# A change to a kernel

A Trainium2 kernel in Tile. Each change is traced through the code before it is run; then its result is given, and at the end why.

## The inputs

From the reference program:

~~~python
D_MODEL = 1024
BATCH = 1
SEQ = 2048
DEPTH = 1
HEAD_DIM = 64
MIX_WIDTH = D_MODEL
ATTN_WIDTH = MIX_WIDTH // 2
ATTN_Q_HEADS = ATTN_WIDTH // HEAD_DIM
ATTN_KV_HEADS = 2
KV_WIDTH = ATTN_KV_HEADS * HEAD_DIM
WINDOW = 128
ATTN_BLOCK = 128
RWKV_WIDTH = MIX_WIDTH // 4
RWKV_HEADS = RWKV_WIDTH // HEAD_DIM
DECAY_LORA = 64
ICLR_LORA = 64
RWKV_LN_EPS = 64e-5
GLA_VAL_WIDTH = MIX_WIDTH // 4
GLA_HEADS = 4
GLA_VAL_DIM = GLA_VAL_WIDTH // GLA_HEADS
GLA_KEY_WIDTH = GLA_VAL_WIDTH // 2
GLA_KEY_DIM = GLA_KEY_WIDTH // GLA_HEADS
GLA_GATE_LORA = 16
GLA_GATE_NORMALIZER = 16.0
GLA_CHUNK = 64
IN_SPLITS = (ATTN_WIDTH, KV_WIDTH, KV_WIDTH, ATTN_WIDTH,
             3 * RWKV_WIDTH, RWKV_WIDTH,
             GLA_KEY_WIDTH, GLA_KEY_WIDTH, GLA_VAL_WIDTH, GLA_VAL_WIDTH)
IN_WIDTH = 2 * ATTN_WIDTH + 2 * KV_WIDTH + 4 * RWKV_WIDTH + 2 * GLA_KEY_WIDTH + 2 * GLA_VAL_WIDTH
NORM_EPS = 1e-6
CHUNK = 64
Q_BLOCK = 128
EPS = 1e-6
N_HEADS_A = 8
N_KV_A = 2
N_IDX_HEADS = 8
def setup_inputs(seed=0):
    out = dict(first_inputs(seed))
    for name, value in second_inputs(seed + 1).items():
        if name != "x":
            out[name + "_2"] = value
    return out
def setup_inputs(seed=0):
    import zlib
    import numpy as np
    out = dict(_drawn_inputs(seed))
    spreads = {}
    factors = {'norm_post': 3.296,
     'attn_sinks': 8.0,
     'rwkv_mu_w': 8.0,
     'rwkv_mu_a': 2.94,
     'rwkv_w1': 3.865,
     'rwkv_w2': 3.975,
     'rwkv_a0': 6.757,
     'rwkv_k_k': 8.0,
     'rwkv_k_a': 4.717,
     'rwkv_ln_w': 5.855,
     'rwkv_ln_b': 8.0,
     'gla_gk_b': 5.833,
     'gla_norm_w': 5.874,
     'norm_g_2': 6.221,
     'merge_bias_2': 8.0,
     'q_norm_g_2': 8.0,
     'k_norm_g_2': 8.0}
    for name, (base, spread) in spreads.items():
        noise = np.random.default_rng([zlib.crc32(name.encode()), seed]).standard_normal(out[name].shape)
        drawn = base * np.exp(spread * noise) if base else spread * noise
        out[name] = __import__('jax').numpy.asarray(drawn.astype(out[name].dtype))
    for name, factor in factors.items():
        out[name] = (out[name] * factor).astype(out[name].dtype)
    return out
~~~

## The kernel

This version passes the check below. Parts that the changes do not touch are left out, as marked.

~~~python
import heapq
import math
from contextlib import ExitStack
import concourse.bass as bass
import concourse.tile as tile
from concourse import mybir
F32 = mybir.dt.float32
F32R = mybir.dt.float32r
BF16 = mybir.dt.bfloat16
I32 = mybir.dt.int32
U16 = mybir.dt.uint16
U8 = mybir.dt.uint8
# ... lines 13 to 18 left out
D = 1024
KT = D // 128
NQ = 4
QT = T // NQ
# ... lines 23 to 29 left out
WB, WQ = 2, 3
# ... lines 31 to 44 left out
class Op:
    __slots__ = ("eng", "name", "args", "kw", "preds", "succs", "cost", "start", "end", "more", "ways", "kind", "port")
class Plan:
    BASE = 16512
    SBUF = 53200
    def __init__(self, tc, ctx):
# ... lines 51 to 53 left out
        self.pitch = {}
# ... lines 55 to 59 left out
        self.bank_names = {b.name: i for i, b in enumerate(self.banks)}
# ... lines 61 to 66 left out
    def dram_tensor(self, *a, **k):
        return self.nc.dram_tensor(*a, **k)
    def tile_pool(self, name, bufs=1, top=False):
# ... lines 70 to 92 left out
    def place(self, a, n, dtype):
        key = (a, n, dtype)
        if key not in self.places:
            t = self.nc.alloc_sbuf_tensor_at("arena", [128, n // 4], dtype, offset=self.BASE + a).ap()
            self.places[key] = t
            self.start[t.tensor.name] = a
        return self.places[key]
# ... lines 100 to 108 left out
    def region(self, ap):
        name = ap.tensor.name
        key = (name, ap.offset, tuple(map(tuple, ap.ap)), str(ap.dtype))
        r = self.memo.get(key)
        if r is None:
            r = self.memo[key] = self.find(name, ap)
        return r
    def find(self, name, ap):
        dims = [tuple(d) for d in ap.ap]
        if name in self.pitch:
            pitch = self.pitch[name]
            r0, c0 = divmod(ap.offset, pitch)
            r1, c1 = r0, c0
            for st, n in dims:
                if st % pitch == 0:
                    r1 += st // pitch * (n - 1)
                else:
                    c1 += st * (n - 1)
            return ("dram", [(name, 0)], r0, r1 + 1, c0, c1 + 1)
# ... lines 128 to 130 left out
        pitch, np_ = dims[0]
        p0, off = divmod(ap.offset, pitch)
# ... lines 133 to 139 left out
        for i, (st, n) in enumerate(free):
# ... lines 141 to 150 left out
    def record(self, eng, name, args, kw):
# ... lines 152 to 158 left out
        o.kind = kind(name, reads) if eng == "tensor" else None
# ... lines 160 to 162 left out
        for aps, w in ((reads, False), (writes, True)):
            for ap in aps:
                r = self.region(ap)
                if r is not None:
# ... lines 167 to 169 left out
    def touch(self, o, i, r, write, name):
        space, keys, p0, p1, c0, c1 = r
        exclusive = write or space == "psum"
        for k in keys:
            key = (space, k)
            rec = self.used.get(key)
            if rec is None:
                self.used[key] = [(i, p0, p1, c0, c1, exclusive, name)]
                continue
            out = []
            for e in rec:
                j, q0, q1, d0, d1, w, was = e
                if q0 < p1 and p0 < q1 and (space != "dram" or d0 < c1 and c0 < d1):
                    if (exclusive or w) and j != i:
                        o.preds[j] = o.preds.get(j, False) or w
                        if space == "psum" and not (d0 < c1 and c0 < d1) or name != was:
                            o.more.add(j)
                    if exclusive and p0 <= q0 and q1 <= p1 and (space != "dram" or c0 <= d0 and d1 <= c1):
                        continue
                out.append(e)
            e = (i, p0, p1, c0, c1, exclusive, name)
            if e not in out:
                out.append(e)
            self.used[key] = out
    def walk(self, first, arcs, rank, take):
# ... lines 195 to 199 left out
        self.kind = None
# ... lines 201 to 207 left out
        while count < len(ops):
# ... lines 209 to 218 left out
            if e == "tensor" and ops[i].kind != self.kind:
                i = self.alike(i, avail[e], rank)
            elif e in self.held and self.until(ops[i], e, t) > t + WAIT:
                i = self.aside(i, avail[e], rank, done, e, t)
                if i is None:
# ... lines 224 to 226 left out
            if later is not None:
# ... lines 228 to 255 left out
    def alike(self, i, heap, rank):
        seen = [(-rank[i], i)]
        while heap and len(seen) < LOOK and -heap[0][0] > rank[i] - NEAR:
            x = heapq.heappop(heap)
            seen.append(x)
            if self.ops[x[1]].kind == self.kind:
                break
        best = seen.pop() if self.ops[seen[-1][1]].kind == self.kind else seen.pop(0)
# ... lines 264 to 266 left out
    def forward(self, rank, goal):
        ops = self.ops
        end, seq, dma = [0.0] * len(ops), [], [0.0]
        def take(i, e, t, now, avail, done):
# ... lines 271 to 289 left out
            else:
# ... lines 291 to 293 left out
                if e == "tensor":
                    if o.kind != self.kind:
                        now[e] = o.end = o.end + SWITCH
                    self.kind = o.kind
# ... lines 298 to 302 left out
    def backward(self, end):
# ... lines 304 to 308 left out
        def take(i, e, t, now, avail, done):
# ... lines 310 to 314 left out
            else:
# ... lines 316 to 318 left out
                if e == "tensor":
                    if o.kind != self.kind:
                        now[e] = tail[i] = tail[i] + SWITCH
                    self.kind = o.kind
# ... lines 323 to 327 left out
    def order(self):
        ops = self.ops
        for i, o in enumerate(ops):
# ... lines 331 to 337 left out
        for k in range(PASSES):
# ... lines 339 to 342 left out
            if best is None or total < best[0]:
# ... lines 344 to 363 left out
class Engine:
    def __init__(self, plan, name):
        self.plan, self.eng = plan, name
    def __getattr__(self, name):
        def call(*args, **kw):
            self.plan.record(self.eng, name, args, kw)
        return call
class Pool:
    def __init__(self, plan, bufs, top):
        self.plan, self.bufs, self.top, self.rings = plan, bufs, top, {}
    def __enter__(self):
        return self
    def __exit__(self, *exc):
        for slots, _ in self.rings.values():
            for s in slots:
                self.plan.give(*s)
    def reserve(self, **tags):
        for tag, (bufs, size) in tags.items():
            self.rings[tag] = [[self.plan.take(size, self.top) for _ in range(bufs)], 0]
    def tile(self, shape, dtype, name=None, tag=None, bufs=None):
# ... lines 384 to 388 left out
        if tag not in self.rings:
            self.rings[tag] = [[self.plan.take(n * size, self.top) for _ in range(bufs or self.bufs)], 0]
# ... lines 391 to 394 left out
        ap = self.plan.place(a, room, F32R if dtype == F32R else F32)[0:shape[0], 0:-(-n * size // 4)]
# ... lines 396 to 401 left out
    def same(self, ap, tag):
        r = self.rings[tag]
        t = self.plan.place(*r[0][r[1] % len(r[0])], F32)
        return bass.AP(tensor=t.tensor, offset=ap.offset, ap=ap.ap)
def is_ap(x):
    return hasattr(x, "tensor") and hasattr(x, "ap")
def operands(name, args, kw):
    reads, writes = [], []
    for i, x in enumerate(args):
# ... lines 411 to 418 left out
def others(eng, name, args, kw, reads, writes):
    if eng in ("tensor", "sync") or len(writes) != 1:
        return []
    if width(writes[0]) < 64:
        if name == "tensor_scalar" and eng != "scalar" and kw.get("op1") and all(x.dtype == F32 and x.space != PSUM for x in reads + writes):
# ... lines 424 to 428 left out
    if name in TT or name == "tensor_tensor" and kw.get("op") in TT.values():
# ... lines 430 to 435 left out
    if name == "activation" and args[2] in (AF.Copy, AF.Identity):
        scale, bias = kw.get("scale", 1.0), kw.get("bias")
    elif name == "tensor_copy":
        pass
    elif name == "tensor_scalar" and kw.get("op0") == OP.mult and (args[3] is None or args[3] == 0.0 and kw.get("op1") == OP.add):
# ... lines 441 to 448 left out
    if eng != "vector":
        if bias is not None:
# ... lines 451 to 455 left out
    if eng != "gpsimd" and onchip and bias is None:
        ways.append(("gpsimd", "tensor_scalar", (out, args[1], scale, 0.0), {"op0": OP.mult, "op1": OP.add}))
    return ways
PAIRS = {"tensor_tensor", "tensor_add", "tensor_sub", "tensor_mul", "scalar_tensor_tensor", "tensor_tensor_scan",
         "copy_predicated", "tensor_tensor_reduce"}
def port(name, reads):
    if name not in PAIRS:
        return False
    return all(reads[i].space != PSUM for i in (0, -1 if name == "scalar_tensor_tensor" else 1))
def kind(name, reads):
    if name == "transpose":
        return "transpose"
    return reads[0].dtype == F32R, reads[0].shape[0] == 128
def width(ap):
    n = 1
    for d in list(ap.shape)[1:]:
        n *= d
    return n
def price(eng, name, args, kw, reads, writes):
    out = writes[0]
    n = max([width(out)] + [width(r) for r in reads])
    psum = any(r.space == PSUM for r in reads)
    column = any(width(r) == 1 for r in reads) and width(out) > 0
    if eng == "sync":
        return list(out.shape)[0] * width(out) * ITEM[out.dtype] / 360.0
    if eng == "tensor":
        m, n = width(reads[0]), width(out)
        if name == "transpose":
            return 0.84 * max(m, n) + 2.5
        return 2 * max(0.835 * n, 0.835 * m) + 2.5 if reads[0].dtype == F32 else max(0.417 * n, 0.835 * m) + 13
    if eng == "scalar":
        extra = 93 * ((len(writes) > 1) + sum(is_ap(kw.get(k)) for k in ("scale", "bias")))
        return 0.833 * width(reads[0]) + (51 if psum else 94) + extra
    if eng == "gpsimd":
        if kw.get("op") == OP.pow:
            return 300 + 165 * n
        if name == "scalar_tensor_tensor":
            return 80 + 1.42 * n
        if name == "tensor_scalar":
            return (152 + n if kw.get("op1") else 91 + 3.5 * n) + 115 * (len(reads) - 1)
        return {"memset": 40 + 0.83 * n, "iota": 100 + 1.75 * n, "tensor_copy": 100 + 3.5 * n}.get(name, 100 + 2.2 * n)
    if name == "memset":
        return 10 + 0.5 * n
    fast = name in ("tensor_scalar", "tensor_copy") and not psum and len(writes) == 1 or all(ITEM[r.dtype] == 2 for r in reads + writes[:1] if width(r) > 1) \
        and name.startswith("tensor_") and len(writes) == 1 and name != "tensor_tensor_scan"
    if n == 1:
        return 129 if name == "tensor_scalar" and len(reads) > 1 else 118 if name == "scalar_tensor_tensor" else 70
    if name == "tensor_tensor_scan":
        return 69 + 2.2 * n
    if out.shape[0] < 128 and len(reads) > 1:
        return 1.04 * n + 160
    return (0.52 if fast else 1.04) * n + 69 + (61 if column else 0)
LAG = {"tensor": {"vector": 198, "scalar": 198, "gpsimd": 240, "tensor": 0},
       "vector": {"tensor": 135, "scalar": 112, "gpsimd": 160, "vector": 127},
       "scalar": {"tensor": 155, "vector": 135, "gpsimd": 182, "scalar": 150},
       "gpsimd": {"tensor": 115, "vector": 95, "scalar": 90, "gpsimd": 96}}
def lag(a, b, data):
    if a.eng == b.eng and not data:
        return 0.0
    if a.eng == "sync":
        return 900.0
    if b.eng == "sync":
        return 100.0
    return LAG[a.eng][b.eng]
def dram(ap, offset, pattern):
    return bass.AP(tensor=ap.tensor, offset=ap.offset + offset, ap=pattern)
class Kern:
    def __init__(self, tc, A, ctx):
        self.tc = self.nc = self.plan = Plan(tc, ctx)
        self.A = A
        self.const = self.plan.tile_pool("const")
        self.wp = self.plan.tile_pool("wp", WB)
        self.qp = self.plan.tile_pool("qp", 2)
        self.st = self.plan.tile_pool("st", 2)
        self.const.reserve(ident=(1, 512), few=(1, 64), cols=(1, 448), hmb=(1, 64), cos=(1, 512), sin=(1, 512),
                           hps=(1, 64), rcnt=(1, 256))
        self.st.reserve(hss=(2, 64), hr=(2, 64), oss=(2, 64), orr=(2, 64), ht=(3, 2112), stg=(3, 2048), hx=(2, 4288))
# ... lines 533 to 538 stand in the diff
        ap = self.A[name] if name in self.A else self.nc.dram_tensor("scr_" + name, shape, F32, kind="Internal").ap()
        self.plan.pitch[ap.tensor.name] = pitch or shape[-1]
        return ap
    def bank(self, tag, bufs=None):
        return self.plan.bank(tag, bufs)
    def copy(self, out, in_, scale=None, eng=None):
        if eng is None:
            self.alt ^= 1
            eng = "a" if self.alt else "v"
        if eng == "a":
            self.nc.scalar.activation(out, in_, AF.Copy, scale=1.0 if scale is None else scale)
        elif scale is None:
            self.nc.vector.tensor_copy(out, in_)
        else:
            self.nc.vector.tensor_scalar(out, in_, scale, None, op0=OP.mult)
    def pool(self, op, out, a, b):
        op = {"add": OP.add, "sub": OP.subtract, "mul": OP.mult}[op]
        self.nc.gpsimd.tensor_tensor(out, a, b, op=op)
    def tt(self, op, out, a, b, pool):
        op = {"add": OP.add, "sub": OP.subtract, "mul": OP.mult}[op]
        (self.nc.gpsimd if pool else self.nc.vector).tensor_tensor(out, a, b, op=op)
    def sub(self, out, a, b, pool):
        self.pool('sub', out, a, b) if pool else self.nc.vector.tensor_sub(out, a, b)
    def rsqrt(self, out, in_):
        self.nc.gpsimd.tensor_tensor(out, in_, self.mhalf[:in_.shape[0], :1].to_broadcast(list(in_.shape)), op=OP.pow)
    def setup(self):
        nc, A, const = self.nc, self.A, self.const
        self.ident = const.tile([128, 128], F32, name="ident")
        nc.gpsimd.iota(self.ident, pattern=[[1, 128]], base=0, channel_multiplier=-1,
                       allow_small_or_imprecise_dtypes=True)
        nc.vector.tensor_scalar(self.ident, self.ident, 0.0, None, op0=OP.is_equal)
        few = const.tile([128, 3], F32, name="few")
        self.ones1, self.mhalf, self.zero = (few[:, i:i + 1] for i in range(3))
        nc.vector.memset(self.zero, 0.0)
        nc.vector.memset(self.ones1, 1.0)
        nc.vector.memset(self.mhalf, -0.5)
        rows = [("norm_pre", A["norm_pre"], 8), ("ada_b", A["ada_b"], 24),
                ("mu_w", A["rwkv_mu_w"], 8), ("mu_a", A["rwkv_mu_a"], 8),
                ("norm_g_2", A["norm_g_2"], 8), ("merge_bias", A["merge_bias_2"], 16),
                ("mu_rkv", A["rwkv_mu_rkv"], 6), ("w0", A["rwkv_w0"], 2), ("a0", A["rwkv_a0"], 2),
                ("k_k", A["rwkv_k_k"], 2), ("k_a", A["rwkv_k_a"], 2), ("r_k", A["rwkv_r_k"], 2),
                ("ln_w", A["rwkv_ln_w"], 2), ("ln_b", A["rwkv_ln_b"], 2), ("gk_b", A["gla_gk_b"], 1),
                ("pool_scale", A["pool_scale_2"], 4), ("gla_nw", A["gla_norm_w"], 1)]
        n = sum(r[2] for r in rows)
        sp = self.x0
        rt = sp.tile([128, 128], F32, name="rt")
        o = 0
        self.col = {}
        for name, ap, k in rows:
            if name == "gla_nw":
                for s in range(2):
                    nc.sync.dma_start(rt[o:o + 1, 64 * s:64 * s + 64],
                                      dram(ap, 0, [[64, 1], [1, 64]]))
            else:
                nc.sync.dma_start(rt[o:o + k, :], dram(ap, 0, [[128, k], [1, 128]]))
            self.col[name] = o
            o += k
        p = self.bank("d", ND)
        nc.tensor.transpose(p[:, :n], rt[:n, :], self.ident[:n, :n])
        self.cols = const.tile([128, n], F32, name="cols")
        nc.vector.tensor_copy(self.cols, p[:, :n])
    def cv(self, name, i=0, n=1):
        o = self.col[name] + i
        return self.cols[:, o:o + n]
    def ada(self):
        nc, A, const = self.nc, self.A, self.const
        c8 = self.c1.tile([8, 128], F32, name="c8")
        nc.sync.dma_start(c8, dram(A["c"], 0, [[128, 8], [1, 128]]))
        p = self.bank("mt", NT)[:, :8]
        nc.tensor.transpose(p, c8, self.ident[:8, :8])
        cact = self.cact = self.c1.tile([128, 8], F32, name="cact")
        th = self.c1.tile([128, 8], F32, name="cth")
        nc.scalar.activation(th, p, AF.Tanh, scale=0.5)
        nc.vector.tensor_scalar(th, th, 0.5, 0.5, op0=OP.mult, op1=OP.add)
        nc.vector.tensor_mul(cact, th, p)
# ... lines 614 to 617 left out
        for n, (j, eng) in enumerate(EJ):
# ... lines 619 to 662 left out
    def build_h(self, key, src, q, G, shift):
        nc = self.nc
        self.h[key] = hi, lo = self.qtile(q % 2)
        raw = self.qp.same(lo, f"qlo{q % 2}")
        spare = self.qp.same(hi, f"qhi{q % 2}")
        mode = BX[q] if key[0] == "x" else BY[q]
        if key[0] == "y" and q < 2 and F < 28 and mode == "s":
            mode = "a"
        for pr in range(2):
            ss = self.st.tile([128, 2], F32, name="hss")
            xs = []
            for i in range(2):
                x = raw[:, i::2, 256 * pr:256 * pr + 256] if pr or key[0] == "y" and q > 1 else \
                    self.st.tile([128, 1064], F32, name="hx", bufs=2)[:, :D].rearrange("p (b c) -> p b c", c=256)
                row = (q * QT + 256 * pr + 128 * i) * D
                rows = [[D, 128], [256, 4], [1, 256]]
                nc.sync.dma_start(x, dram(src, row, rows))
                if key[0] == "y":
                    a = spare[:, i::2, 256:512]
                    nc.sync.dma_start(a, dram(self.A["x"], row, rows))
                    nc.vector.scalar_tensor_tensor(x, x, self.r1[q][:, 2 * pr + i:2 * pr + i + 1], a,
                                                   op0=OP.mult, op1=OP.add)
                    nc.sync.dma_start(dram(self.d_x1, row, rows), x)
                    j = a
                else:
                    j = self.half_row().bitcast(BF16).rearrange("p (b c) -> p b c", c=256)
                xs.append(x)
                nc.scalar.activation(j, x, AF.Square, accum_out=ss[:, i:i + 1])
            r = self.st.tile([128, 2], F32, name="hr")
            nc.gpsimd.tensor_scalar(r, ss, 1.0 / D, 1e-6, op0=OP.mult, op1=OP.add)
            self.rsqrt(r, r)
            for i in range(2):
                nc.vector.tensor_scalar(xs[i], xs[i], r[:, i:i + 1], None, op0=OP.mult)
            ts = slice(256 * pr, 256 * pr + 256)
            for k in range(0, KT, 2):
                p = self.bank("d", ND).rearrange("p (k t) -> p k t", k=2)
                for kk in range(2):
                    for i in range(2):
                        nc.tensor.transpose(p[:, kk, 128 * i:128 * i + 128],
                                            xs[i][:, k // 2, 128 * kk:128 * kk + 128], self.ident)
                for kk in range(2):
                    g = G[:, k + kk:k + kk + 1]
                    if mode == "s":
                        nc.scalar.activation(hi[:, k + kk, ts], p[:, kk], AF.Copy, scale=g)
                        nc.vector.scalar_tensor_tensor(lo[:, k + kk, ts], p[:, kk], g, hi[:, k + kk, ts],
                                                       op0=OP.mult, op1=OP.subtract)
                    elif shift is None:
                        if mode == "a":
                            nc.scalar.activation(raw[:, k + kk, ts], p[:, kk], AF.Copy, scale=g)
                        else:
                            nc.vector.tensor_scalar(raw[:, k + kk, ts], p[:, kk], g, None, op0=OP.mult)
                    else:
                        b = shift[:, k + kk:k + kk + 1]
                        if mode == "a":
                            nc.scalar.activation(raw[:, k + kk, ts], p[:, kk], AF.Identity, scale=g, bias=b)
                        else:
                            nc.vector.tensor_scalar(raw[:, k + kk, ts], p[:, kk], g, b, op0=OP.mult, op1=OP.add)
                if key[0] == "y" and q < 2 and F < 28:
                    nc.sync.dma_start(dram(self.d_h, k * 128 * T + q * QT + ts.start, [[T, 128], [128 * T, 2], [1, 256]]),
                                      raw[:, k:k + 2, ts])
                if mode != "s":
                    nc.scalar.activation(hi[:, k:k + 2, ts], raw[:, k:k + 2, ts], AF.Copy)
                    self.sub(lo[:, k:k + 2, ts], raw[:, k:k + 2, ts], hi[:, k:k + 2, ts], B1)
    def rows_early(self, q):
        nc = self.nc
        self.h["x", q] = hi, lo = self.qtile(q)
        raw = self.qp.same(lo, f"qlo{q}")
        for pr in range(2):
            xs = [self.x0.tile([128, D], F32, name="ex", bufs=EX) for _ in range(2)]
            ss = self.st.tile([128, 2], F32, name="hss")
            for i, x in enumerate(xs):
                t0 = q * QT + 256 * pr + 128 * i
                nc.sync.dma_start(x, self.A["x"][0, t0:t0 + 128, :])
                nc.scalar.activation(self.half_row().bitcast(BF16), x, AF.Square, accum_out=ss[:, i:i + 1])
            r = self.st.tile([128, 2], F32, name="hr")
            nc.gpsimd.tensor_scalar(r, ss, 1.0 / D, 1e-6, op0=OP.mult, op1=OP.add)
            self.rsqrt(r, r)
            for i in range(2):
                nc.vector.tensor_scalar(xs[i], xs[i], r[:, i:i + 1], None, op0=OP.mult)
            for k in range(0, KT, 2):
                p = self.bank("d", ND).rearrange("p (k t) -> p k t", k=2)
                for kk in range(2):
                    for i in range(2):
                        nc.tensor.transpose(p[:, kk, 128 * i:128 * i + 128],
                                            xs[i][:, 128 * (k + kk):128 * (k + kk) + 128], self.ident)
                self.copy(raw[:, k:k + 2, 256 * pr:256 * pr + 256], p, eng="a")
        return hi, lo, raw
    def split_early(self, hi, lo, raw):
        nc = self.nc
        for k in range(KT):
            nc.vector.tensor_scalar(raw[:, k], raw[:, k], self.G1[:, k:k + 1], self.shift[:, k:k + 1],
                                    op0=OP.mult, op1=OP.add)
            nc.scalar.activation(hi[:, k], raw[:, k], AF.Copy)
            self.sub(lo[:, k], raw[:, k], hi[:, k], k % 2)
    def weights(self, src, row, k, pitch, c0, n):
# ... lines 758 to 763 stand in the diff
        else:
# ... lines 765 to 770 stand in the diff
        n = len(ks)
        for i, k in enumerate(ks):
            w = k if wk is None else wk[i]
            nc.tensor.matmul(p, whi[:, w], hhi[:, k], start=first and i == 0, stop=False)
            nc.tensor.matmul(p, whi[:, w], hlo[:, k], start=False, stop=False)
            nc.tensor.matmul(p, wlo[:, w], hhi[:, k], start=False, stop=last and i == n - 1)
    def dense(self, keys, wsrc, epilogue):
        whi, wlo = self.weights(*wsrc)
        for key in keys:
            q, (hi, lo) = key[1], self.h[key]
            p = self.bank("d", ND)
            self.mm3(p, whi, wlo, hi, lo, range(KT))
            epilogue(q, p)
    def stage(self):
        return self.st.tile([128, QT], F32, name="stg", tag="stg", bufs=3)
    def proj1_scratch(self):
        S = self.scratch
        self.d_wx = S("wx", [D, 384])
        names = ["lora0", "lora1", "gk", "r0", "r1", "k0", "k1", "v0", "v1", "rg0", "rg1", "gq", "gkk",
                 "gv0", "gv1", "gg0", "gg1", "ak", "av"]
        self.P1 = {n: S("p1_" + n, [128, T]) for n in names}
        self.d_aq, self.d_ag = S("p1_aq", [512, T]), S("p1_ag", [512, T])
        for i in range(4):
            self.P1[f"aq{i}"], self.P1[f"ag{i}"] = (d[128 * i:128 * i + 128] for d in (self.d_aq, self.d_ag))
    def proj1_setup(self):
        nc, A = self.nc, self.A
        with self.tc.tile_pool(name="p1s", bufs=2, top=True) as sp:
            gk2 = sp.tile([16, 128], F32, name="gk2", bufs=1)
            nc.sync.dma_start(gk2, dram(A["gla_gk2"], 0, [[128, 16], [1, 128]]))
            g1 = sp.tile([128, KT, 16], F32, name="g1", bufs=1)
            nc.sync.dma_start(g1, dram(A["gla_gk1"], 0, [[16, 128], [2048, KT], [1, 16]]))
            for s, (nm, w) in enumerate((("mu_w", "rwkv_w1"), ("mu_a", "rwkv_a1"))):
                w1 = sp.tile([128, KT, 64], F32, name="w1")
                nc.sync.dma_start(w1, dram(A[w], 0, [[64, 128], [64 * 128, KT], [1, 64]]))
                b = sp.tile([128, KT, 64], F32, name="wb")
                nc.vector.tensor_mul(b, w1, self.cv(nm, 0, 8)[:, :, None].to_broadcast([128, KT, 64]))
                a = sp.tile([128, KT, 64], F32, name="wa")
                nc.vector.tensor_sub(a, w1, b)
                for t, o in ((a, 0), (b, 128)):
                    nc.sync.dma_start(dram(self.d_wx, o + 64 * s, [[384, 128], [384 * 128, KT], [1, 64]]), t)
            for k in range(KT):
                p = self.bank("d", ND)
                nc.tensor.transpose(p[:16, :128], g1[:, k, :], self.ident)
                gt = sp.tile([16, 128], F32, name="gt")
                nc.vector.tensor_copy(gt, p[:16, :128])
                p2 = self.bank("d", ND)
                nc.tensor.matmul(p2[:, :128], gt, gk2, start=True, stop=True)
                wg = sp.tile([128, 128], F32, name="wg")
                nc.vector.tensor_copy(wg, p2[:, :128])
                nc.sync.dma_start(dram(self.d_wx, k * 128 * 384 + 256, [[384, 128], [1, 128]]), wg)
    def tiles1(self):
        nc, A = self.nc, self.A
        W = A["w_in"]
        base = {"aq": 0, "ak": 512, "av": 640, "ag": 768, "r": 1280, "k": 1536, "v": 1792, "rg": 2048,
                "gq": 2304, "gkk": 2432, "gv": 2560, "gg": 2816}
        def pair_cols(c0, i):
            def load(raw):
                for s in range(2):
                    nc.sync.dma_start(raw[:, :, 64 * s:64 * s + 64],
                                      dram(W, c0 + 64 * i + 256 * s, [[3072, 128], [128 * 3072, KT], [1, 64]]))
            return (load, 0, KT, 0, 0, 128)
        def plain(name, scale=None):
            def f(q, p):
                t = self.stage()
                self.copy(t, p, scale)
                nc.sync.dma_start(self.P1[name][:, q * QT:(q + 1) * QT], t)
            return f
        def silu2(name):
            def f(q, p):
                th = self.stage()
                nc.scalar.activation(th, p, AF.Tanh, scale=0.5)
                t = self.stage()
                nc.vector.scalar_tensor_tensor(t, th, 1.0, p, op0=OP.add, op1=OP.mult)
                nc.sync.dma_start(self.P1[name][:, q * QT:(q + 1) * QT], t)
            return f
        def cols(nm, i, ep=plain, *a):
            name = f"{nm}{i}" if i is not None else nm
# ... lines 848 to 908 left out
    def rwkv_prep(self, q, wk):
        nc = self.nc
        t0 = q * QT
        c0 = q * 8
# ... lines 913 to 929 left out
        for p in range(2):
# ... lines 931 to 941 left out
            for i, nm in enumerate("rkv"):
# ... lines 943 to 979 left out
            nc.vector.tensor_copy(self.pc[:, p, c0:c0 + 8].rearrange("p (a b) -> p a b", b=2), pe[:, :, :, 64])
# ... lines 981 to 989 left out
            nc.sync.dma_start(self.d_ar[p, :, c0:c0 + 8, :], ar.rearrange("p a s t -> p (a s t)"))
            for g in range(2):
                for hp in range(2):
# ... lines 993 to 1005 left out
                    nc.sync.dma_start(self.d_am[h, :, c0 + 4 * g:c0 + 4 * g + 4, :], am)
                    for par in range(2):
                        ps_ = slice(64 * par, 64 * par + 64)
                        dst = dram(self.d_l, (h * 32 + c0 + 4 * g + par) * 4096,
                                   [[64, 64], [2 * 4096, 2], [1, 64]])
                        nc.sync.dma_start(dst, am[ps_, :, par, 64 * par:64 * par + 64])
            for g in range(2):
# ... lines 1013 to 1019 left out
                nc.sync.dma_start(self.d_bkt[p, :, c0 + 4 * g:c0 + 4 * g + 4, :], bt)
# ... lines 1021 to 1059 left out
    def rwkv_chain(self, tt, wk):
        nc = self.nc
        t0 = tt * 128
        c0 = 2 * tt
        am = wk.tile([128, 4, 2, 128], F32, name="amc")
        nc.sync.dma_start(am, dram(self.d_am, c0 * 128, [[32 * 128, 128], [128 * 32 * 128, 4], [1, 256]]))
        ar = wk.tile([128, 2, 2, 128], F32, name="arc")
        nc.sync.dma_start(ar, dram(self.d_ar, c0 * 128, [[32 * 128, 128], [128 * 32 * 128, 2], [1, 256]]))
        bt = wk.tile([128, 2, 2, 128], F32, name="btc")
        nc.sync.dma_start(bt, dram(self.d_bkt, c0 * 128, [[32 * 128, 128], [128 * 32 * 128, 2], [1, 256]]))
        xt = wk.tile([128, 4, 64], F32, name="xtc")
        sav = wk.tile([128, 2, 4, 64], F32, name="sav")
        for par in range(2):
            nc.sync.dma_start(xt[64 * par:64 * par + 64],
                              dram(self.d_x, (c0 + par) * 4096, [[64, 64], [32 * 4096, 4], [1, 64]]))
# ... lines 1075 to 1083 left out
        py = self.bank("o", 1)
        for par in range(2):
            c = c0 + par
# ... lines 1087 to 1148 left out
    def gla_setup(self):
        nc, const = self.nc, self.c1
        self.gmask = {}
        with self.tc.tile_pool(name="gs", bufs=2) as sp:
# ... lines 1153 to 1178 left out
    def gla(self, q, wk, AT):
# ... lines 1180 to 1183 left out
        def load(name):
# ... lines 1185 to 1187 left out
        z, qq, kk = load("gk"), load("gq"), load("gkk")
        vs = [load("gv0"), load("gv1")]
# ... lines 1190 to 1244 left out
        for a in range(4):
            ts = slice(128 * a, 128 * a + 128)
            pt = self.bank("mt", NT)
            for i, x in enumerate((ke, vs[0], vs[1])):
# ... lines 1249 to 1291 left out
    def attn1_setup(self, pool):
# ... lines 1293 to 1300 left out
        with self.tc.tile_pool(name="as", bufs=1) as sp:
# ... lines 1302 to 1376 left out
                p = self.bank("mt", NT)
                for i in range(4):
                    nc.tensor.transpose(p[:, 128 * i:128 * i + 128], sc[:, i, 128 * b:128 * b + 128], self.ident)
                x = wk.tile([128, 512], F32, name="apx", bufs=1)
                hi = wk.tile([128, 512], F32R, name="aph", tag="aphl", bufs=4)
                lo = wk.tile([128, 512], F32R, name="apl", tag="aphl", bufs=4)
                nc.scalar.activation(x, p, AF.Copy)
                nc.scalar.activation(hi, p, AF.Copy)
                self.sub(lo, x, hi, P2)
                vhi, vlo = (vs[b][:, c + s:c + s + 2].rearrange("p a v -> p (a v)") for c in (0, 3))
                nc.tensor.matmul(po, vhi, hi, start=s == 0 and b == 0, stop=False)
                nc.tensor.matmul(po, vlo, hi, start=False, stop=False)
                nc.tensor.matmul(po, vhi, lo, start=False, stop=s == 1 and b == nb - 1)
        gf = gt.rearrange("p i t -> p (i t)")
        nc.vector.scalar_tensor_tensor(gf, po, 0.5, gf, op0=OP.mult, op1=OP.mult)
        nc.sync.dma_start(dram(self.yT, t0, [[T, 128], [128 * T, 4], [1, 128]]), gt)
    def mixers(self, half):
        nc = self.nc
        tiles = range(8 * half, 8 * half + 8)
        qs = (2 * half, 2 * half + 1)
        with self.tc.tile_pool(name="gl", top=True) as gk:
            AT = gk.tile([128, 4, 4, 64], F32, name="AT")
            nc.gpsimd.memset(AT, 0.0)
            for i in range(2):
                nc.gpsimd.memset(gk.tile([128, 8, 4, 32], F32, name="qu", bufs=2), 0.0)
            with self.tc.tile_pool(name="rw", bufs=2) as wk:
                self.rwkv_loras(wk)
                for q in qs:
                    self.rwkv_prep(q, wk)
            with self.tc.tile_pool(name="rs") as wk:
                self.rwkv_solve(half, wk)
            for q in qs:
                self.gla(q, gk, AT)
        with self.tc.tile_pool(name="rc", bufs=2) as wk, self.tc.tile_pool(name="at", bufs=2, top=True) as ak:
            self.attn1_setup(ak)
            if half:
                self.av_prev = self.attn1_values(8 * half - 1, ak)
            for tt in tiles:
                self.attn1(tt, ak)
                self.rwkv_chain(tt, wk)
    def load_split(self, src, q, perm=None):
        nc = self.nc
        hi, lo = self.qtile(q % 2)
        raw = self.qp.same(lo, f"qlo{q % 2}")
        for k in range(0, KT, 2):
            nc.sync.dma_start(raw[:, k:k + 2], dram(src, k * 128 * T + q * QT, [[T, 128], [128 * T, 2], [1, QT]]))
            for i in (k, k + 1):
                nc.scalar.activation(hi[:, i], raw[:, i], AF.Copy)
                self.sub(lo[:, i], raw[:, i], hi[:, i], B2)
        return hi, lo
    def dense_s(self, q, h, wa, wb, width, epilogue):
        nc = self.nc
        hi, lo = h
        g = 512 // width
        ps = [self.bank("d", ND).rearrange("p (i c) -> p i c", i=g) for _ in range(4 // g)]
        for u, w in enumerate((wa, wb)):
            whi, wlo = self.weights(*w)
            for i in range(4):
                ts = slice(128 * i, 128 * i + 128)
                p = ps[i // g][:, i % g]
                for j in range(4):
                    k = 4 * u + j
                    nc.tensor.matmul(p, hi[:, k, ts], whi[:, j], start=k == 0 and i % g == 0, stop=False,
                                     skip_group_check=True)
                    nc.tensor.matmul(p, hi[:, k, ts], wlo[:, j], start=False, stop=False, skip_group_check=True)
                    nc.tensor.matmul(p, lo[:, k, ts], whi[:, j], start=False, stop=k == KT - 1,
                                     skip_group_check=True)
        for i in range(0, 4, g):
            epilogue(4 * q + i, ps[i // g])
    def out1(self, q, during=()):
        nc, A = self.nc, self.A
        h = self.load_split(self.yT, q)
        W = A["w_out"]
        def perm_rows(c0):
            def load(raw):
# ... lines 1452 to 1458 stand in the diff
                self.build(*during)
            g = self.stage()[:, :256]
            nc.sync.dma_start(g, dram(self.d_grow, 256 * j, [[0, 128], [1, 256]]))
            def ep(tt, p):
                t = self.stage().rearrange("p (i c) -> p i c", i=2)
                nc.vector.tensor_mul(t, p, g[:, None, :].to_broadcast([128, 2, 256]))
                for i in range(2):
                    jk = self.half_row(256).bitcast(BF16)[:, :256]
                    nc.scalar.activation(jk, p[:, i], AF.Square, accum_out=ss[:, tt % 4 + i, j:j + 1])
                nc.sync.dma_start(dram(self.d_y, tt * 128 * D + 256 * j, [[D, 128], [128 * D, 2], [1, 256]]), t)
            self.dense_s(q, h, perm_rows(256 * j), (W, 512, 4, D, 256 * j, 256), 256, ep)
        r = self.r1[q] = self.st.tile([128, 4], F32, name="orr")
        nc.vector.tensor_reduce(r, ss, AX.X, OP.add)
        nc.gpsimd.tensor_scalar(r, r, 1.0 / D, 1e-6, op0=OP.mult, op1=OP.add)
        self.rsqrt(r, r)
    def setup2(self):
        nc, A, const = self.nc, self.A, self.const
        S = self.scratch
        self.d_x1 = S("x1", [T, D])
        self.d_y = S("y", [T, D])
        self.d_h = S("h", [KT, 128, T])
        self.r1 = {}
        self.d_p2 = S("p2", [T, 1064])
        self.d_q = S("q", [T, 512])
        names = [f"za{i}" for i in range(4)] + [f"ub{i}" for i in range(4)] + [f"zb{i}" for i in range(4)]
        names += [f"g{i}" for i in range(16)]
        self.P2 = {n: S("p2_" + n, [128, T]) for n in names}
        self.d_a = S("a", [4, 128, T])
        self.hmb = const.tile([128, 16], F32, name="hmb")
        nc.vector.tensor_scalar(self.hmb, self.cv("merge_bias", 0, 16), 0.5, None, op0=OP.mult)
        self.cos = const.tile([128, NTT, 8], F32, name="cos")
        self.sin = const.tile([128, NTT, 8], F32, name="sin")
        sp = self.x0
        pi32 = sp.tile([NTT, 128], I32, name="pi32")
        nc.sync.dma_start(pi32, dram(A["positions_2"], 0, [[128, NTT], [1, 128]]))
        pf = sp.tile([NTT, 128], F32, name="pf")
        nc.vector.tensor_copy(pf, pi32)
        p = self.bank("d", ND)
        nc.tensor.transpose(p[:, 0:NTT], pf, self.ident[:NTT, :NTT])
        pos = sp.tile([128, NTT], F32, name="pos")
        nc.vector.tensor_copy(pos, p[:, 0:NTT])
        ang = sp.tile([128, NTT, 8], F32, name="ang")
        for i in range(8):
            nc.vector.tensor_scalar(ang[:, :, i], pos, 500000.0 ** (-i / 8), None, op0=OP.mult)
        n = sp.tile([128, NTT, 8], F32, name="nturn")
        nc.vector.tensor_scalar(n, ang, 1.0 / (2 * math.pi), 12582912.0, op0=OP.mult, op1=OP.add)
        nc.vector.tensor_scalar(n, n, -12582912.0, None, op0=OP.add)
        for c in two_pi_parts():
            nc.vector.scalar_tensor_tensor(ang, n, -c, ang, op0=OP.mult, op1=OP.add)
        c = sp.tile([128, NTT, 8], F32, name="cr")
        nc.scalar.activation(c, ang, AF.Abs)
        nc.vector.tensor_scalar(c, c, -0.5, math.pi / 2, op0=OP.mult, op1=OP.add)
        nc.scalar.activation(ang, ang, AF.Sin, scale=0.5)
        nc.scalar.activation(c, c, AF.Sin)
        nc.vector.scalar_tensor_tensor(self.sin, ang, 2.0, c, op0=OP.mult, op1=OP.mult)
        nc.vector.tensor_mul(c, ang, ang)
        nc.vector.tensor_scalar(self.cos, c, -2.0, 1.0, op0=OP.mult, op1=OP.add)
    def proj2_rows(self, key, during=()):
        nc, W = self.nc, self.A["w_in_2"]
        q, h = key[1], self.h[key]
        for c in range(0, 1024, 256):
            if c == 256 * PM and during:
                self.build(*during)
            def ep(tt, p):
                t = self.stage().rearrange("p (i c) -> p i c", i=2)
                self.copy(t, p)
                nc.sync.dma_start(dram(self.d_p2, tt * 128 * 1064 + c, [[1064, 128], [128 * 1064, 2], [1, 256]]), t)
            self.dense_s(q, h, (W, 0, 4, 4648, c, 256), (W, 512, 4, 4648, c, 256), 256, ep)
        n = 40
        whi, wlo = self.weights(W, 0, KT, 4648, 1024, n)
        p = self.bank("d", ND)[:n]
        self.mm3(p, whi, wlo, *h, range(KT))
        t = self.stage()[:n]
        self.copy(t, p)
        p = self.bank("d", ND)[:, :4 * n].rearrange("p (i c) -> p i c", i=4)
# ... lines 1534 to 1538 left out
    def tiles2(self):
# ... lines 1540 to 1562 left out
        return [((W, 0, KT, 4648, c0 + 128 * i, 128), ep(f"{nm}{i}", i))
                for nm, n, c0, ep in (("za", 4, 1064, silu2), ("ub", 4, 1576, plain), ("zb", 4, 2088, silu2),
                                      ("g", 16, 2600, gate)) for i in range(n)]
    def attn2_setup(self, pool):
        nc, A = self.nc, self.A
        self.plan.give(*self.st.rings["hx"][0].pop())
        pool.reserve(kst=(1, 16384), vhl=(1, 16384), kis=(1, 8192), row=(RW, 8192), xh=(XH, 4096), xl=(XL, 4096),
# ... lines 1570 to 1578 left out
        self.plan.junk = (self.junk.tensor.name, self.junk2.tensor.name)
# ... lines 1580 to 1597 left out
    def flip(self, dst, src):
        m = src.shape[1]
        for g in range(0, m, 4):
            k = min(4, m - g)
            p = self.bank("mt", NT)
            for i in range(k):
                self.nc.tensor.transpose(p[:, 128 * i:128 * i + 128], src[:, g + i], self.ident)
            self.copy(dst[:, g:g + k], p[:, :128 * k].rearrange("p (m t) -> p m t", t=128), eng="a")
    def attn2_prep(self, tt, wk):
        nc = self.nc
        if tt < 11:
            x = wk.same(self.vhl, "vhl").rearrange("p t k d -> p (t k d)")[:, 11 * 256:11 * 256 + 1064]
# ... lines 1610 to 1738 left out
    def attn2(self, tt, bias, wk):
# ... lines 1740 to 1744 left out
        for kv in range(2):
# ... lines 1746 to 1761 left out
            for pair in range(2):
                rows = []
                for h in (2 * pair, 2 * pair + 1):
                    x = wk.tile([128, T], F32, name="row", bufs=RW)[:, :n]
                    rows.append(x)
                    for ci, (c, m) in enumerate(chunks):
# ... lines 1768 to 1828 left out
    def pooled(self, g, q):
# ... lines 1830 to 1840 left out
        src, o, n = u, 1, QT + 15
# ... lines 1842 to 1844 left out
        while k < w:
            d = dst[0]
            lo += k
            self.pool('add', d[:, lo:], src[:, lo:], src[:, lo - k:QT + 16 - k])
            src, dst = d, dst[::-1]
            k *= 2
        r = dst[0]
        nc.vector.scalar_tensor_tensor(r[:, 16:], src[:, 16:], 1.0 / w, u[:, 16:], op0=OP.mult, op1=OP.subtract)
        if q == 0:
            nc.vector.tensor_mul(src[:, 16:32], src[:, 16:32], self.rcnt[:, g])
            nc.vector.tensor_sub(r[:, 16:32], src[:, 16:32], u[:, 16:32])
# ... lines 1856 to 1863 left out
    def out2_pooled(self, q):
# ... lines 1865 to 1871 left out
        raw = self.qp.same(ys[1], "qlo1")
        self.branch("w_branch_b_2", 8, q, hi[:, 4:8], lo[:, 4:8], lambda j, g, p: nc.vector.scalar_tensor_tensor(
            raw[:, j], g, 1.0, p, op0=OP.add, op1=OP.mult))
        return (hi, lo), ys, raw
    def branch(self, name, i, q, hi, lo, out):
        nc = self.nc
        for jj in range(0, 8, 2):
            whi, wlo = self.weights(self.A[name], 0, 4, D, 128 * jj, 256)
            for j in (jj, jj + 1):
# ... lines 1881 to 1884 left out
                self.mm3(p, whi[:, :, c], wlo[:, :, c], hi, lo, range(4))
                out(j, g, p)
    def out2(self, q, parts):
        nc, A = self.nc, self.A
        (hi, lo), (yhi, ylo), raw = parts
# ... lines 1890 to 1897 left out
        def merge(j, g, p):
            nc.vector.scalar_tensor_tensor(g, g, 1.0, p, op0=OP.add, op1=OP.mult)
            y = raw[:, j]
# ... lines 1901 to 1904 left out
        W = A["w_out_2"]
# ... lines 1906 to 1928 left out
def body(tc, A):
    with ExitStack() as ctx:
        K = Kern(tc, A, ctx)
        tc = K.plan
# ... lines 1933 to 1938 left out
        def dense(tiles, name, qs):
            for src, ep in tiles:
                K.dense([(name, q) for q in qs], src, ep)
        with tc.tile_pool(name="c1", bufs=1) as K.c1:
            with tc.tile_pool(name="x0", bufs=1, top=True) as K.x0:
                K.setup()
                parts = K.rows_early(0)
                K.ada()
                K.split_early(*parts)
# ... lines 1948 to 1978 left out
        with tc.tile_pool(name="a2", bufs=1) as wk:
# ... lines 1980 to 2014 left out
            for q in range(4):
                if q == WQ:
                    room = {t: wk.rings[t][0][0][0] for t in ("kis", "qi", "xl")}
                    K.wp.rings["wlo"][0] += [(room["kis"], 4096), (room["kis"] + 4096, 4096)]
                    K.wp.rings["whi"][0] += [(room["qi"], 4096), (room["xl"], 4096)]
                parts = K.out2_pooled(q)
                K.wpool = WP[q]
                K.out2(q, parts)
        K.plan.emit()
# ... lines 2024 to 2028 left out
def kernel(**inputs):
# ... lines 2030 to 2034 left out
    for name in _INS:
        a = np.ascontiguousarray(inputs[name])
        arrays["in_" + name] = a
        A[name] = nc.dram_tensor("in_" + name, a.shape, mybir.dt.from_np(a.dtype), kind="ExternalInput").ap()
    A["out"] = nc.dram_tensor("out_0", (1, T, D), F32, kind="ExternalOutput").ap()
# ... lines 2040 to 2043 left out
~~~

## The check

Each version is built for the chip and then run in the instruction-level simulator with its race detector on. The run must end, and the outputs must be finite and agree with the reference within bounds. A version can fail by a data race, a semaphore race, a deadlock, NaN or inf, wrong values, a read of memory that it has not written, or a refusal by the build. The simulator fills memory that was never written with NaN and refuses most reads of bytes that still belong to an earlier tile. Tile gives a tile its slot at its first write; tiles of one tag take their slots in the order in which the code first writes them, while other ready work may be reordered; a deadlock over slots is found when the kernel is built.

## Change 1, to the kernel above

~~~diff
--- before.py
+++ after.py
@@ -533,6 +533,8 @@
         self.wp.reserve(wlo=(WB, 4096), whi=(WB, 4096))
         self.qp.reserve(qhi0=(1, 16384), qlo0=(1, 16384), qhi1=(1, 16384), qlo1=(1, 16384))
         self.alt = 0
+        self.kept = {}
+        self.perm = {}
         self.wpool = W1
         self.h = {}
     def scratch(self, name, shape, pitch=None):
@@ -758,6 +760,13 @@
         nc = self.nc
         wlo = self.wp.tile([128, 1024], F32R, name="wlo")[:, :k * n].rearrange("p (k n) -> p k n", k=k)
         whi = self.wp.tile([128, 1024], F32R, name="whi")[:, :k * n].rearrange("p (k n) -> p k n", k=k)
+        key = (src if callable(src) else src.tensor.name, row, c0, n)
+        kept = self.kept.get(key)
+        parts = whi.bitcast(F32), wlo.bitcast(F32)
+        if kept is not None:
+            for i, x in enumerate(parts):
+                nc.sync.dma_start(x, kept[:, i])
+            return whi, wlo
         raw = self.wp.same(wlo, "wlo")
         if callable(src):
             src(raw)
@@ -765,6 +774,11 @@
             nc.sync.dma_start(raw, dram(src, row * pitch + c0, [[pitch, 128], [128 * pitch, k], [1, n]]))
         nc.scalar.activation(whi, raw, AF.Copy)
         self.sub(wlo, raw, whi, self.wpool)
+        d = self.nc.dram_tensor(f"scr_w{len(self.kept)}", [128, 2, k, n], F32, kind="Internal").ap()
+        self.plan.pitch[d.tensor.name] = 2 * k * n
+        self.kept[key] = d
+        for i, x in enumerate(parts):
+            nc.sync.dma_start(d[:, i], x)
         return whi, wlo
     def mm3(self, p, whi, wlo, hhi, hlo, ks, first=True, last=True, wk=None, m=None):
         nc = self.nc
@@ -1452,7 +1466,7 @@
                 for s in range(2):
                     nc.sync.dma_start(raw[64 * s:64 * s + 64],
                                       dram(W, 256 * s * D + c0, [[D, 64], [64 * D, 4], [1, 256]]))
-            return (load, 0, 4, 0, 0, 256)
+            return (self.perm.setdefault(c0, load), 0, 4, 0, 0, 256)
         ss = self.st.tile([128, 4, 4], F32, name="oss")
         for j in range(4):
             if j == OM and during:
~~~

### Trace

1. Hunks in order.
- `Kern.__init__`: two empty dicts, `self.kept` and `self.perm`. No memory.
- `weights`, top: forms `key = (src or tensor name, row, c0, n)`. On a hit it fills the current `whi` and `wlo` slots by two sync DMAs from a DRAM copy and returns.
- `weights`, bottom: on a miss it makes a DRAM tensor `scr_w{N}` of shape [128, 2, k, n], registers its pitch as 2·k·n, and stores both halves with two sync DMAs.
- `out1`: `perm_rows` returns `self.perm.setdefault(c0, load)` instead of a fresh closure.

2. Ring positions on a hit. `wlo` is taken and then `whi`, before the lookup, so both rings advance once per call on either path, as before. Each tile is 1024 × 4 = 4096 bytes. `raw = self.wp.same(wlo, "wlo")` is now skipped on a hit. `same` reads the ring's current position without advancing it, so skipping it shifts nothing.

3. Is the key too small, since `k` and `pitch` are absent? Within one tensor name the pitch is constant: 4648 for `w_in_2`; D for `w_out` and `w_branch_b_2`. For k: a tile has 1024 columns, so n = 256 allows k up to 4. The printed n = 256 calls all use k = 4: `(W, 0, 4, 4648, c, 256)`, `(W, 512, 4, ...)`, `(self.A[name], 0, 4, D, 128 * jj, 256)`. Printed n = 128 calls use KT = 8, and n = 40 uses KT. Rows 0 and 512 differ in the key. In `proj2_rows` c = 0, 256, 512, 768; in `branch` jj = 0, 2, 4, 6 gives c0 = 0, 256, 512, 768. No two printed contents share a key. The `out2` weight calls and part of `tiles1` are left out.

4. Callable keys. `pair_cols(c0, i)` returns `(load, 0, KT, 0, 0, 128)`, so the numbers after `load` are equal for every i; only the function object separates them. Each call defines a new `load`, and the dict holds a reference, so an identity cannot be recycled. A rebuilt tile list would only miss and store again. In `out1`, j = 0..3 gives c0 = 0, 256, 512, 768. For q = 0 the four closures enter `self.perm`; for q = 1 to 3 the same four come back. The old closure captures its own `c0` and the same `W = A["w_out"]`, both unchanged. So q = 3, j = 3 reads the copy made at q = 0, j = 3, and the bytes agree.

5. Can the source have changed between the miss and a hit? Input weights are ExternalInput and never written. `d_wx` is scratch, written in `proj1_setup`: three groups of columns, 0..127, 128..255 and 256..383. No later writer is printed. A copy is stale only if something rewrites `scr_wx` after the first use, and nothing shown does.

6. Are the new DRAM accesses tracked? `find` works from `self.pitch`. With k = 8, n = 128 the pitch is 2048. `d[:, 0]` has offset 0 and steps 2048 × 128, 128 × 8, 1 × 128: rows 0..127, columns 0 + 128·7 + 127, so 0..1023. `d[:, 1]` has offset 1024, `divmod` (0, 1024), columns 1024..2047. For k = 4, n = 256: again 2048. For n = 40: pitch 640, halves 0..319 and 320..639. The free steps are never multiples of the pitch, so none is misread as rows. The pitch is registered before the first DMA is recorded. A later read of the same half overlaps exactly the earlier write; in `touch`, `(exclusive or w) and j != i` with w true adds the predecessor. Same-queue issue would not be an ordering by itself, since the Trainium skill's DMA page says completion is not FIFO per issuing engine; the edge fixes the order in which the plan emits the two, and Tile adds the wait for the store. It is the same route that `scr_y` and `scr_x1` take.

7. SBUF hazards. On a miss, the stores read `whi` after the activation and `wlo` after `self.sub`. `wlo` shares bytes with `raw`; the existing subtract is elementwise in place and the store follows as a recorded reader. The next call that takes the slot (two calls later with WB = 2) writes `raw` or DMA-fills `wlo`; the store is in the record as a reader and becomes a predecessor. On a hit, the fill DMA is a write to the slot, so it waits for the matmuls of the earlier tenant, and the new matmuls wait for it. `place` keeps distinct F32 and F32R handles over one address, and `name != was` puts cross-name pairs in `o.more`. `.bitcast` views are already recorded for `half_row().bitcast(BF16)`, so a view with changed dtype resolves; an equal-size one has the same offsets.

8. The late ring growth at `q == WQ` = 3: `wlo` gains two 4096-byte slots inside `kis`, `whi` gains the `qi` and `xl` slots. These are ordinary slots to the new DMA. k·n·4 = 4096 bytes fits each.

9. Is the DMA legal? Both sides are F32, so nothing casts. The skill says a float32r destination always casts and casting is for GpSimd only; `whi.bitcast(F32), wlo.bitcast(F32)` avoids exactly that on `nc.sync`. DRAM rows are k·n contiguous elements over 128 partitions, so descriptor counts stay small. F32 transport preserves bits, so reloaded `whi` and `wlo` equal the rounded ones.

10. Could the build object that a float32r matmul operand was filled by an F32 DMA rather than by a rounding instruction? The matmul reads `whi` through the F32R handle, and its last writer on a hit is the DMA. The Trainium skill does not say that such a producer is refused. This stays an open risk without a printed line that settles it.

11. Names. `scr_w{len(self.kept)}` is unique because each store adds one key. Printed scratch names (`wx`, `p1_...`, `x1`, `y`, `h`, `p2`, `p2_...`, `q`, `a`) give no `scr_w0`. Each copy is 1 MiB at most, small against HBM.

12. Weighing. Keys separate all printed weight contents, the regions are exact, and stores and reloads carry recorded edges. The riskiest new access is the reload `nc.sync.dma_start(x, kept[:, i])`: its DRAM order is closed by `self.plan.pitch[d.tensor.name] = 2 * k * n`, and its dtype by the bitcast. The remaining doubt is a build rule on float32r producers. The forecast is that the version passes.

Verdict before the run: it passes the check (chance of passing: 70 in 100).

### Result

The version passed the check. It also gave the right result on a Trainium2 chip.

## Why change 1 passed

A near version read memory that it had not written, or went out of bounds:

~~~text
RuntimeError: Attempt to read data for sbuf tensor arena_114 (id: 54) accessed memory that's potentially conflicting with
  - arena_113 (line 96, 
~~~

From that version to this one:

~~~diff
--- before.py
+++ after.py
@@ -763,10 +763,10 @@
         key = (src if callable(src) else src.tensor.name, row, c0, n)
         kept = self.kept.get(key)
-        parts = self.wp.same(whi, "whi"), self.wp.same(wlo, "wlo")
+        parts = whi.bitcast(F32), wlo.bitcast(F32)
         if kept is not None:
             for i, x in enumerate(parts):
                 nc.sync.dma_start(x, kept[:, i])
             return whi, wlo
-        raw = parts[1]
+        raw = self.wp.same(wlo, "wlo")
         if callable(src):
             src(raw)
~~~

The place that could most easily have broken is the view used for the copies. `place` makes a separate `arena` tensor for each `(a, n, dtype)`, so a slot's F32 and F32R handles are two tensors over the same bytes. On a miss, `nc.scalar.activation(whi, raw, AF.Copy)` and the subtract write through the F32R handles. On a hit, the matmuls read through them. `parts = whi.bitcast(F32), wlo.bitcast(F32)` keeps that tensor and changes only the dtype, so the stores read, and the reloads fill, the tensor that the other side uses.

The near version took `self.wp.same(whi, "whi"), self.wp.same(wlo, "wlo")`, which are the F32 handles. Its first store would read bytes last written under the F32R name. The message reports this kind of read: data for `arena_114` is "potentially conflicting with" `arena_113`. It does not name the instruction; likely it is the store of `whi` on the first miss.

The deciding rule comes from the message and the stated check: for most reads, bytes must be read through the tensor that last wrote them. The older `raw` handle is safe because it is both written and read under its own name before `wlo` overwrites it.

DRAM order rests on `self.plan.pitch[d.tensor.name] = 2 * k * n`, which lets `touch` link store and reload.

The trace in hindsight. Steps 6, 7 and 9 decided it: exact DRAM regions, recorded edges and an F32 view for sync DMA. Step 7 noted that `place` keeps distinct handles over one address, but it did not ask whether a read through the other handle is refused. It credited `bitcast` with resolving the region, and step 9 with avoiding a cast, so the risk that broke the near version stayed unclosed. The pass settles step 10's doubt about F32R operands filled by DMA, for build, simulator and this chip run. Steps 2, 6 and 7 lean on left-out lines of `Pool.tile`, `find` and `record`; steps 3 and 5 cover only printed calls and writers.

To carry over. When a change adds DMAs that store or refill a slot having handles of two dtypes, check that each read uses the same underlying tensor as the last write; here a `bitcast` keeps the tensor, while `same` switches to another.
